# A change to a kernel

A Trainium2 kernel in raw Bass. Each change is traced through the code before it is run; then its result is given, and at the end why.

## The inputs

From the reference program:

~~~python
D_MODEL = 1024
BATCH = 1
SEQ = 512
DEPTH = 1
CHUNK = 64
EPS = 1e-6
SSD_WIDTH = D_MODEL // 2
SSD_HEAD_DIM = 64
SSD_HEADS = SSD_WIDTH // SSD_HEAD_DIM
SSD_GROUPS = 2
SSD_HEADS_PER_GROUP = SSD_HEADS // SSD_GROUPS
SSD_STATE = 128
CONV_WIDTH = 4
SSD_CONV_CH = SSD_WIDTH + 2 * SSD_GROUPS * SSD_STATE
DIFF_WIDTH = D_MODEL - SSD_WIDTH
DIFF_HEADS = 4
DIFF_VDIM = DIFF_WIDTH // DIFF_HEADS
DIFF_QKDIM = DIFF_VDIM // 2
ROPE_DIM = DIFF_QKDIM // 4
ROPE_THETA = 500000.0
Q_BLOCK = 128
QK_COLS = DIFF_HEADS * 2 * DIFF_QKDIM
SPLITS = (SSD_WIDTH,
          SSD_WIDTH + SSD_CONV_CH,
          SSD_WIDTH + SSD_CONV_CH + SSD_HEADS,
          SSD_WIDTH + SSD_CONV_CH + SSD_HEADS + QK_COLS,
          SSD_WIDTH + SSD_CONV_CH + SSD_HEADS + 2 * QK_COLS)
IN_COLS = SPLITS[-1] + DIFF_WIDTH
MIX_WIDTH = SSD_WIDTH + DIFF_WIDTH
PEER_HEADS = 8
N_KEYS = 128
N_EXPERTS = N_KEYS * N_KEYS
PEER_KEY_DIM = 256
PEER_HALF = PEER_KEY_DIM // 2
PEER_TOPK = 16
def setup_inputs(seed: int = 0) -> dict:
    key = jax.random.key(seed)
    ks = jax.random.split(key, 24)
    f32 = jnp.float32
    nrm = lambda k, shape, sc: jax.random.normal(k, shape, f32) * sc
    L = DEPTH
    dt0 = jnp.exp(jax.random.uniform(ks[5], (L, SSD_HEADS), f32) * (math.log(0.1) - math.log(0.001)) + math.log(0.001))
    return {
        'x': nrm(ks[0], (BATCH, SEQ, D_MODEL), 1.0),
        'mix_norm_w': 1.0 + nrm(ks[1], (L, D_MODEL), 0.05),
        'w_in': nrm(ks[2], (L, D_MODEL, IN_COLS), D_MODEL ** -0.5),
        'conv_w': nrm(ks[3], (L, CONV_WIDTH, SSD_CONV_CH), CONV_WIDTH ** -0.5),
        'conv_b': nrm(ks[4], (L, SSD_CONV_CH), 0.02),
        'dt_bias': dt0 + jnp.log(-jnp.expm1(-dt0)),
        'a_log': jnp.log(jax.random.uniform(ks[6], (L, SSD_HEADS), f32, 1.0, 16.0)),
        'd_skip': 1.0 + nrm(ks[7], (L, SSD_HEADS), 0.1),
        'ssd_norm_w': 1.0 + nrm(ks[8], (L, SSD_WIDTH), 0.05),
        'q_norm_w': 1.0 + nrm(ks[9], (L, DIFF_QKDIM), 0.05),
        'k_norm_w': 1.0 + nrm(ks[10], (L, DIFF_QKDIM), 0.05),
        'lambda_q1': nrm(ks[11], (L, DIFF_QKDIM), 0.1),
        'lambda_k1': nrm(ks[12], (L, DIFF_QKDIM), 0.1),
        'lambda_q2': nrm(ks[13], (L, DIFF_QKDIM), 0.1),
        'lambda_k2': nrm(ks[14], (L, DIFF_QKDIM), 0.1),
        'subln_w': 1.0 + nrm(ks[15], (L, DIFF_VDIM), 0.05),
        'w_out': nrm(ks[16], (L, MIX_WIDTH, D_MODEL), MIX_WIDTH ** -0.5),
        'ffn_norm_w': 1.0 + nrm(ks[17], (L, D_MODEL), 0.05),
        'peer_w_q': nrm(ks[18], (L, D_MODEL, PEER_HEADS * PEER_KEY_DIM), D_MODEL ** -0.5),
        'peer_sub_keys': nrm(ks[19], (L, PEER_HEADS, 2, N_KEYS, PEER_HALF), PEER_HALF ** -0.5),
        'peer_u': nrm(ks[20], (L, N_EXPERTS, D_MODEL), D_MODEL ** -0.5),
        'peer_v': nrm(ks[21], (L, N_EXPERTS, D_MODEL), 0.5),
    }
def setup_inputs(seed=0):
    import zlib
    import numpy as np
    out = dict(_drawn_inputs(seed))
    spreads = {}
    factors = {}
    for name, (base, spread) in spreads.items():
        noise = np.random.default_rng([zlib.crc32(name.encode()), seed]).standard_normal(out[name].shape)
        drawn = base * np.exp(spread * noise) if base else spread * noise
        out[name] = __import__('jax').numpy.asarray(drawn.astype(out[name].dtype))
    for name, factor in factors.items():
        out[name] = (out[name] * factor).astype(out[name].dtype)
    return out
~~~

## The kernel

This version passes the check below. Parts that the changes do not touch are left out, as marked.

~~~python
import math
import numpy as np
import concourse.bass as bass
from concourse import mybir
from contextlib import ExitStack
F32 = mybir.dt.float32
I32 = mybir.dt.int32
U32 = mybir.dt.uint32
ALU = mybir.AluOpType
ACT = mybir.ActivationFunctionType
AXX = mybir.AxisListType.X
P = 128
SEQ, DM = 512, 1024
NB = SEQ // P
KC = DM // P
HALF = 512
# ... lines 17 to 19 left out
CB = CONVC // P
DH, QKD, VD = 4, 64, 128
# ... lines 22 to 24 left out
PH, TOPK, NKEY, NEXP = 8, 16, 128, 128 * 128
NSLOT = PH * TOPK
NEG = -3.0e38
NHALFW = 4
RING = 5
# ... lines 30 to 34 left out
NUNIT = HB * NSLOT // UNIT
# ... lines 36 to 38 left out
LATE = 5
# ... lines 40 to 44 left out
C_ID, C_IOTA, C_TRI, C_COS, C_SIN = 0, 128, 256, 384, 384 + NB * RD
NCONST = C_SIN + NB * RD
V_MIX, V_SSD, V_SUB, V_CW, V_CB = 0, 8, 12, 13, 13 + CB * CONVW
V_FIRST = V_CB + CB
V_FFN = V_FIRST + TOPK
NCOLP = V_FFN + KC
COVER = (0, 2, 16), (2, 4, 8), (4, 8, 4), (8, 16, 2)
NCAND = sum((end - first) * n for first, end, n in COVER)
FIRST_OF = [sum((min(a, end) - first) * n for first, end, n in COVER if first < a) for a in range(TOPK)]
def bc(ap, axis, n):
    a = ap.unsqueeze(axis)
    shape = list(a.shape)
    shape[axis] = n
    return a.broadcast_to(shape)
# ... lines 59 to 76 left out
def work_order():
    on = lambda names, b: [(n, b) for n in names.split()]
    many = lambda name, first, end: [(name, i) for i in range(first, end)]
    stream = row_stream()
    place = [0]
    def rows(m):
        out = []
        while place[0] < len(stream) and (m or stream[place[0]][0] not in ("ru", "rv")):
            item = stream[place[0]]
            m -= item[0] in ("ru", "rv")
            out.append(item)
            place[0] += 1
        return out
    place_of_row = lambda: sum(kind in ("ru", "rv") for kind, _ in stream[:place[0]])
    o = many("x", 0, 4) + on("dt", 0) + many("x", 4, 5) + on("dt", 1) + many("cv", 0, 1) + many("x", 5, 6)
    o += many("cv", 1, 2) + many("x", 6, 7) + many("cv", 2, 4) + many("x", 7, 8) + on("acs", 0) + many("cv", 4, 8) + on("hl ea", 0)
    o += on("z", 0) + on("z", 1) + on("D S1 M", 0) + on("q", 0) + on("q", 1) + on("S2", 0) + on("k", 0) + on("S3", 0) + on("D", 1)
    o += on("S1 M", 1) + on("qs q1", 0) + on("k", 1) + on("S2", 1) + on("q2", 0) + on("ks k1", 0) + on("v", 0) + on("S3", 1)
    o += on("k2", 0) + on("v", 1) + many("qt", 0, 4)
    def attention(first, end, after, between):
        out = on("A", first) + on("A", first + 1) + between[:1] + on("c", first) + between[1:]
        for i in range(first, end):
            ended = [0] if i == DH else []
            out += on("B", i)
            for b in ended:
# ... lines 102 to 123 stand in the diff
    after[7] += on("N n2", 1) + on("R0", 0) + on("T", 1) + many("cv", 8, 10) + on("R1 Q", 0) + many("cv", 10, 12)
    after[7] += on("R0", 1) + many("cv", 12, 14) + on("F", 0) + on("R1 Q", 1) + on("U", 0) + on("F", 1) + on("k", 2)
    after[7] += on("U", 1) + on("k", 3)
    o += attention(0, 8, after, on("x", 8))
    def pick(n):
        b, q = n // 4, n % 4
        return many("r", b * PH + 2 * q, b * PH + 2 * q + 2) + on("y yc", n)
    o += many("cv", 14, 16) + many("W", 0, 4) + many("K", 0, 2) + on("ks k1", 1) + many("W", 4, 8) + many("K", 2, 4)
    o += pick(0) + on("z", 2) + on("D", 2) + on("k2", 1) + on("S1", 2) + on("z", 3) + many("qt", 4, 6) + rows(3) + on("M", 2) + rows(6)
    o += on("q", 2) + on("S2", 2) + on("q", 3) + on("S3", 2) + on("D", 3) + rows(4) + on("S1", 3) + rows(2) + on("M", 3) + on("qs q1", 1) + rows(1)
    o += on("v", 2) + on("q2", 1) + on("v", 3) + rows(2) + on("S2", 3) + many("qt", 6, 8) + on("S3", 3) + rows(1)
    at_start = many("W", 8, 9) + rows(2)
    first, second, keys, columns = pick(1)
# ... lines 137 to 147 stand in the diff
    work = []
    for n in (9, 11, 13, 15):
        for q, item in enumerate(many("r", 4 * (n // 2), 4 * (n // 2) + 4)):
            work += [item] + rows(4 - (n >= 13))
            if (n, q) == (13, 1):
                work += on("ws", 2)
        work += on("y", n) + rows(2) + on("yc", n) + rows(1)
        if n in (11, 15):
            work += on("e", n)
    first, second, keys, columns = pick(4)
    work += [first] + on("sel", 0) + rows(9) + on("oh", 0) + [second] + rows(3) + on("oh", 1) + [keys, columns]
    work += rows(1) + on("ws", 3)
    spent, w = 0.0, 0
    for j in range(FIRSTJ):
        o += on("gl", j) if j else []
# ... lines 163 to 168 left out
    for k, j in enumerate(range(FIRSTJ, NKEY)):
        if 0 < g < NGRP - 1:
            o += on("oh", g + 1)
        o += rows(1)
        if k >= 3:
            o += [("gm", n) for n in range(max(0, g - 3), g) if ("gm", n) not in o]
        o += on("gl", j) + on("og", g)
        g += 1
        if k == 2:
            o += on("sel", 1)
        o += on("gw", j - 1)
        o += rows(1 + (k % 4 == 0))
    o += on("gm", NGRP - 1) + on("gw", NKEY - 1)
    first, second, keys, columns = pick(LATE)
    o += rows(2) + [first] + rows(2) + [second] + rows(1) + [keys] + rows(1) + [columns]
    for n in range(LATE + 1, NUNIT):
        first, second, keys, columns = pick(n)
        o += rows(14) + [first] + rows(14) + [second] + rows(12) + [keys] + rows(6) + [columns] + rows(18)
    o += rows(NSLOT * 2 * HB) + many("fin", 0, 2)
    return o
def block_program(nc, x, x_t, w_in, w_dt, w_out, w_q, keys_t, u, u_t, v, rows, ffn_w, cols, consts, out, away, x_kept):
    ctx = ExitStack()
    with ctx:
        def sb(name, shape, dt=F32):
            return ctx.enter_context(nc.sbuf_tensor(name, shape, dt))
        def sem(name):
            return ctx.enter_context(nc.semaphore(name))
        X = sb("X", [P, NB, DM])
        Y = sb("Y", [P, NB, DM])
        T8 = sb("T8", [P, 2, KC, HT])
        BIG = sb("BIG", [P, NKEY * HT])
        place = [0]
        first_of = {}
        def part(n, name=None):
            if name:
                first_of[name] = place[0]
            place[0] += n
            return BIG[:, place[0] - n:place[0]]
        W = part(NHALFW * 4 * HALF).rearrange("p (a n) -> p a n", a=NHALFW)
        XBC = part(CB * (HT + CONVW - 1), "XBC").rearrange("p (c n) -> p c n", c=CB)
# ... lines 209 to 235 left out
        V = part(NB * HALF, "V").rearrange("p (b n) -> p b n", b=NB)
        KT = part(DH * SEQ).rearrange("p (h n) -> p h n", h=DH)
        SCA1 = part(4 * HALF).rearrange("p (a n) -> p a n", a=4)
# ... lines 239 to 243 left out
        CONST = sb("CONST", [P, 2 * P])
        COLS = sb("COLS", [P, NCOLP])
        IDENT = CONST[:, C_ID:C_ID + P]
        IOTA = CONST[:, C_IOTA:C_IOTA + NKEY]
        TRI = TRIC[:, 0:P]
        COS, SIN = TRIC[:, P:P + NB * RD], TRIC[:, P + NB * RD:P + 2 * NB * RD]
        SS = sb("SS", [P, 8 * NB])
        DT = sb("DT", [P, NB, NH])
        DTS = sb("DTS", [P, 6, NB * NH])
        DA = sb("DA", [P, NB, NH])
        ACS = sb("ACS", [P, NB, 2 * NH])
        EACS = sb("EACS", [P, NB, NH])
        DTE = sb("DTE", [P, NB, NH])
        CD = sb("CD", [P, NB, NH])
# ... lines 258 to 263 left out
        SUMS = sb("SUMS", [P, DH * NB, 2])
        RS = sb("RS", [P, 3, DH])
        NSQ = sb("NSQ", [P, NB, NG + DH])
# ... lines 267 to 272 left out
        WC = sb("WC", [P, 8])
        G = sb("G", [P, NB, NSLOT])
# ... lines 275 to 280 left out
        def pick_space(kind):
            nh = 4 if kind == 2 else 2
            m, place = (KT3[:, :, :].rearrange("p a n -> p (a n)") if kind == 1 else SCR[:, 0:1152]), [0]
            def part(n):
                place[0] += n
                return m[:, place[0] - n:place[0]]
            oh = KT3[:, :, :].rearrange("p a n -> p (a n)") if kind == 2 else part(HALF)
# ... lines 288 to 295 stand in the diff
                    part(nh * TOPK).rearrange("p (h k) -> p h k", k=TOPK))
        KEYS_A = Q2F[:, 0:PH * NKEY].rearrange("p (a n) -> p a n", n=NKEY)
        KEYS = Y[:, HB:NB, :].rearrange("p b (a n) -> p (b a) n", n=NKEY)
        ONEHOT = X[:, HB:NB, :].rearrange("p q (a i k) -> p q a i k", a=2, i=NTOK)
        STREAM = [T8[:, 0, 0:4, :].rearrange("p c n -> p (c n)"), T8[:, 0, 4:8, :].rearrange("p c n -> p (c n)"),
                  Y[:, HB, :], Y[:, HB + 1, :]]
        NS = len(STREAM)
        def u_place(j):
            return X[:, j, :] if j in (2, 3) else STREAM[j % NS]
        BANKS = ctx.enter_context(nc.psum_tensor("BANKS", [P, 8, HALF], F32))
        PS = [BANKS[:, i, :] for i in range(8)]
        ld_x = [sem(f"ld_x{i}") for i in range(NB)]
        xw_done, sq_v, f_act = sem("xw_done"), sem("sq_v"), sem("f_act")
        ld_t, ld_cols, diag_ready, scale_full = [sem("ld_t0"), sem("ld_t1")], sem("ld_cols"), sem("diag_ready"), sem("scale_full")
        ld_t_upper, w_first = sem("ld_t_upper"), sem("w_first")
        ld_id, ld_par, ld_fw, ld_keys, ones_set = (sem(n) for n in ("ld_id", "ld_par", "ld_fw", "ld_keys", "ones_set"))
        w_full = [sem(f"w_full{i}") for i in range(NHALFW)]
        sq_done, rs_half, rs_done, y_ready, t_full, t_done = (sem(n) for n in (
            "sq_done", "rs_half", "rs_done", "y_ready", "t_full", "t_done"))
        proj_full, proj_free, fill_full, fill_done, conv_done, xc_done, halo_done = (sem(n) for n in (
            "proj_full", "proj_free", "fill_full", "fill_done", "conv_done", "xc_done", "halo_done"))
        dt_step, dt_act, da_ready = sem("dt_step"), sem("dt_act"), sem("da_ready")
        dab_ready, ssd_in, ssd_in_free, seg_full, seg_ready, seg_exp = (sem(n) for n in (
            "dab_ready", "ssd_in", "ssd_in_free", "seg_full", "seg_ready", "seg_exp"))
        m_ready, xdt_ready, y_full, yoff_full, st_full, y_free, st_ready, y_sq = (sem(n) for n in (
            "m_ready", "xdt_ready", "y_full", "yoff_full", "st_full", "y_free", "st_ready", "y_sq"))
        qk_ready, qk_sq = sem("qk_ready"), sem("qk_sq")
        ut_full, ut_done = sem("ut_full"), sem("ut_done")
        sc_full, mx_ready, exp_done, at_ready, att_full, att_done, pv_full, o_sq = (sem(n) for n in (
            "sc_full", "mx_ready", "exp_done", "at_ready", "att_full", "att_done", "pv_full", "o_sq"))
        yrs_half, yrs_done = sem("yrs_half"), sem("yrs_done")
        res_full, res_free = sem("res_full"), sem("res_free")
        q2_full, q2_done, ks_full, ks_done = (sem(n) for n in ("q2_full", "q2_done", "ks_full", "ks_done"))
        chosen, g_raw, g_exp, idx_ready = (sem(n) for n in ("chosen", "g_raw", "g_exp", "idx_ready"))
        ld_upper = sem("ld_upper")
        t_late, dense_keys, n_half, f_half = sem("t_late"), sem("dense_keys"), sem("n_half"), sem("f_half")
        used, h_ready, gelu_done = sem("used"), sem("h_ready"), sem("gelu_done")
        row_in = [sem(f"row_in{i}") for i in range(RING + MORE)]
        sel_ready, selt_full, selt_done = sem("sel_ready"), sem("selt_full"), sem("selt_done")
        oh_i, oh_abs, oh_ja, gb_full, gm_done, gc_done, gw_done = (sem(n) for n in (
            "oh_i", "oh_abs", "oh_ja", "gb_full", "gm_done", "gc_done", "gw_done"))
# ... lines 337 to 343 stand in the diff
        JOB = {s: n for s, n in nth(("x", "dt", "acs", "z", "q", "k", "v", "qt")).items()}
        fills = [s for s in JOB if s[0] == "x" and s[1] >= CB]
        JOB = {s: n for n, s in enumerate(s for s in JOB if s not in fills)}
        NORMS, TURNS, ROOTS = nth(("N", "F")), nth(("T",)), nth(("q1", "k1", "N"))
        SQUARES, RES = nth(("qs", "ks")), nth(("R0", "R1"))
        ROWSEQ = nth(("ru", "rv"))
        KW, JS, done = {}, {}, [0, 0]
        for step, i in ORDER:
# ... lines 352 to 359 left out
        kind_of = lambda n: 2 if n >= NUNIT else int(n >= LATE)
# ... lines 361 to 364 left out
        POS = {s: i for i, s in enumerate(ORDER)}
        rows_until = lambda step: sum(s[0] in ("ru", "rv") for s in ORDER[:POS[step]])
        FIRST_V = rows_until(("gm", NGRP - 1))
        def spaces():
            in_use = {"K": RING + 3, "ST": RING + 3, "QT": RING + 4, "SEG": RING + 5, "PP": RING + 5, "V": RING + 6}
            def opened(step, name, at, guard, end):
                first = RING + at // DM if name == "XBC" else rows_until(step) + in_use[name] + 1
                return first_of[name] + at, first, guard, end
            tile = lambda name, at: ("gl", min(FIRSTJ, (first_of[name] + at) // HT - 1))
            early = [
                [(("cv", 15), "XBC", 0, (conv_done, 2 * CB))], [(("cv", 15), "XBC", DM, (conv_done, 2 * CB))],
                [(("qt", 5), "K", 0, (proj_full, JOB[("qt", 5)] + 1))], [(("S3", 3), "ST", 0, (y_free, 3 * NB))],
                [(("A", 15), "QT", 0, (sc_full, 32))], [(("C", 15), "SEG", 0, (pv_full, 16))],
                [(("B", 15), "PP", 0, (att_full, 16))], [(("B", 15), "PP", DM, (att_full, 16))]]
# ... lines 379 to 385 left out
        def ring_places():
            free, found, count, last_in = list(range(RING)), [], [0] * (RING + MORE), {}
            left, now, opened = [list(sp) for sp in SPACES], [None] * MORE, {}
            for s, step in enumerate(ROWSEQ):
                for m in range(MORE):
                    if now[m] and POS[step] > POS[now[m][3]]:
# ... lines 392 to 407 left out
        PLACES = ring_places()
# ... lines 409 to 414 left out
        def row_place(s):
            k, _, _, at, _ = PLACES[s]
# ... lines 417 to 446 left out
        def _(sp):
            def load(b):
                sp.dma_start(X[:, b, :], x[b * P:(b + 1) * P, :]).then_inc(ld_x[b], 16)
            def load_tile(n, mat):
                for half in range(2):
                    s = (2 * n + half) % NHALFW
                    sp.dma_start(W[:, s, :], mat[half]).then_inc(w_full[s], 16)
            sp.dma_start(COLS[:], cols).then_inc(ld_cols, 16)
            sp.dma_start(T8[:, 0, 0:4], x_t[:, 0, 0:4]).then_inc(ld_t[0], 16)
            sp.dma_start(W[:, 0, 0:2 * HALF], tiles[0][0][:, 0:2 * HALF]).then_inc(w_first, 16)
            sp.dma_start(T8[:, 0, 4:8], x_t[:, 0, 4:8]).then_inc(ld_t_upper, 16)
            sp.dma_start(W[:, 0, 2 * HALF:], tiles[0][0][:, 2 * HALF:]).then_inc(w_full[0], 16)
            sp.dma_start(W[:, 1, :], tiles[0][1]).then_inc(w_full[1], 16)
            load(2)
            load(3)
            sp.dma_start(CONST[:], consts[:, 0:2 * P]).then_inc(ld_id, 16)
# ... lines 463 to 465 left out
            sp.dma_start(ROWS, rows).then_inc(ld_par, 16)
            for n, mat in enumerate(tiles):
# ... lines 468 to 475 left out
                if n == 18:
                    sp.wait_ge(yoff_full, NB - 1)
# ... lines 478 to 481 left out
                if n in (22, 23):
                    sp.wait_ge(ut_full, 2 * NB - 2 * (n == 22))
                    part = slice((n - 22) * PH, (n - 21) * PH)
                    sp.dma_start(KEYS[:, part, :], keys_t[:, part, :]).then_inc(ld_keys if n == 22 else ld_upper, 16)
# ... lines 486 to 489 left out
            sp.dma_start(x_kept, X[:, HB:NB, :].rearrange("p b n -> p (b n)")).then_inc(x_away, 16)
            for j in range(NKEY):
                if j in (2, 3):
                    sp.wait_ge(x_away, 16)
# ... lines 494 to 502 left out
            for j in range(NKEY):
                if j < NS:
                    sp.wait_ge(hd_full, NKEY - (NKEY - 1 - j) % NS)
                else:
# ... lines 507 to 510 left out
                    if j == 2 * NS:
                        sp.wait_ge(gb_full, NGRP)
                        sp.wait_ge(x_away, 16)
                        sp.dma_start(X[:, HB:NB, :].rearrange("p b n -> p (b n)"), x_kept).then_inc(x_back, 16)
                    sp.wait_ge(vd_full, j - NS + 1)
                sp.dma_start(STREAM[j % NS], v_j[j]).then_inc(v_in[j % NS], 16)
            def store_block(b):
                sp.wait_ge(used, ROWSEQ[("rv", (b + 1) * NSLOT - 1)] + 1)
                sp.dma_start(out[b * P:(b + 1) * P, :], X[:, b, :]).then_inc(stored, 16)
            def store_half(b, n):
                sp.wait_ge(out_ready, 2 * (b - HB) + n + 1)
                part = slice(n * HALF, (n + 1) * HALF)
                sp.dma_start(out[b * P:(b + 1) * P, part], X[:, b, part]).then_inc(stored, 16)
            store_block(0)
# ... lines 525 to 532 stand in the diff
            tile = [0]
            read_by = [(y_free, 6), (y_free, 6)]
            def bank_01(c, signal, count):
                pe.wait_ge(*read_by[c])
                read_by[c] = (signal, count)
                return PS[c]
            def transpose_block(kind, b):
                for c in range(2):
# ... lines 541 to 546 left out
                    if T_BANK(kind, b):
                        pe.wait_ge(exp_done, 16 * (b // 2 + 1))
# ... lines 549 to 670 left out
            def scores(i):
# ... lines 672 to 674 left out
                if i >= 2:
                    pe.wait_ge(exp_done, 2 * (i - 1))
                for j in range(2):
# ... lines 678 to 680 left out
                    last.then_inc(sc_full, 1)
# ... lines 682 to 703 left out
            for step, i in ORDER:
# ... lines 705 to 742 left out
                elif step in ("z", "q", "k", "v"):
                    if i % 2 == 0:
                        n = weights_in()
                    if (step, i) == ("k", 2):
                        pe.wait_ge(exp_done, 16)
# ... lines 748 to 795 left out
                elif step == "gl":
                    if i == 0:
                        pe.wait_ge(y_ready, y_count(1, NB - 1))
# ... lines 799 to 862 left out
        def _(act):
# ... lines 864 to 874 left out
            for b in (2, 3):
                act.wait_ge(ld_x[b], 16)
                nc.scalar.activation(Y[:, b, :], X[:, b, :], ACT.Square, accum_out=SS[:, b:b + 1]).then_inc(sq_done, 1)
# ... lines 878 to 880 left out
            def drain_bank(dst, func=ACT.Copy, view=None, scale=1.0):
# ... lines 882 to 885 left out
                nc.scalar.activation(dst, src, func, scale=scale).then_inc(proj_free, 1)
            for step, i in ORDER:
                if step == "x":
# ... lines 889 to 894 left out
                    else:
                        act.wait_ge(halo_done, 1)
                        act.wait_ge(fill_full, i - CB + 1)
                        nc.scalar.activation(dst, PS[i % 2][:, 0:HT], ACT.Copy).then_inc(fill_done, 1)
                elif step == "cv":
                    act.wait_ge(conv_done, i + 1)
                    nc.scalar.activation(XC[:, i % CB, :], XC[:, i % CB, :], ACT.Silu,
                                         bias=COLS[:, V_CB + i % CB:V_CB + i % CB + 1]).then_inc(xc_done, 1)
                elif step == "dt" and i == 0:
                    drain_bank(DTT, view=lambda t: t[0:NH, :])
                elif step == "dt":
                    drain_bank(DT[:, :, :].rearrange("p b h -> p (b h)"), view=lambda t: t[:, 0:NB * NH])
                    act.wait_ge(dt_step, 1)
                    nc.scalar.activation(DTS[:, 1], DTS[:, 0], ACT.Exp, scale=-1.0).then_inc(dt_act, 1)
# ... lines 909 to 913 left out
                elif step == "acs":
                    drain_bank(ACS[:, :, :].rearrange("p b h -> p (b h)"), view=lambda t: t[:, 0:NB * 2 * NH])
# ... lines 916 to 932 left out
                elif step == "S1":
# ... lines 934 to 937 left out
                    nc.scalar.activation(XS, PS[0][:, :], ACT.Copy).then_inc(ssd_in_free, 1)
                    act.wait_ge(ssd_in, 2 * i + 2)
                    nc.scalar.activation(BM, PS[1][:, 0:NG * P], ACT.Copy).then_inc(ssd_in_free, 1)
                    for g in range(NG):
                        act.wait_ge(seg_full, i * NG + g + 1)
                        for h in range(HPG):
                            hh = g * HPG + h
                            last = nc.scalar.activation(SEG[:, g, h * P:(h + 1) * P], PS[2 + g][:, h * P:(h + 1) * P],
                                                        ACT.Relu, bias=ACS[:, i, hh:hh + 1], scale=-1.0)
                        last.then_inc(seg_ready, 1)
                        act.wait_ge(seg_ready, i * NG + g + 1)
                        nc.scalar.activation(SEG[:, g, :], SEG[:, g, :], ACT.Exp, scale=-1.0).then_inc(seg_exp, 1)
# ... lines 950 to 958 left out
                        last = [t for t, m in SQUARES.items() if m == n - 1][0]
                        act.wait_ge(yrs_half, ROOTS[(last[0][0] + "1", last[1])] + 1)
                    for b in range(2):
                        nc.scalar.activation(SQ[:, b, :], src[:, b, :], ACT.Square).then_inc(qk_sq, 1)
                elif step == "qt":
                    half, dst, b = i // 4, (QT, KT)[(i // 2 + i // 4) % 2], i % 2
# ... lines 965 to 970 stand in the diff
                    if i >= 2:
                        act.wait_ge(att_full, i - 1)
                    for j in range(2):
                        nc.scalar.activation(PP[:, i % 2, j, 0:P * (b + 1)], PS[4 + 2 * (i % 2) + j][:, 0:P * (b + 1)],
                                             ACT.Exp, bias=NMX[:, i % 2, j:j + 1],
                                             accum_out=SUMS[:, i, j:j + 1]).then_inc(exp_done, 1)
                elif step == "B":
                    b = i // DH
# ... lines 979 to 981 left out
                    nc.scalar.activation(AT[:, 0:P * (b + 1)], PS[3][:, 0:P * (b + 1)], ACT.Copy)\
                        .then_inc(att_done, 1)
                elif step == "nq":
                    act.wait_ge(pv_full, DH * (i + 1))
                    for h in range(DH):
                        nc.scalar.activation(TMP[:, 1, h * P:(h + 1) * P], PS[v_bank(i)][:, h * P:(h + 1) * P], ACT.Square,
                                             accum_out=NSQ[:, i, NG + h:NG + h + 1]).then_inc(o_sq, 1)
                elif step == "N":
                    act.wait_ge(yrs_half, ROOTS[(step, i)] + 1)
                    nc.scalar.activation(NSQ[:, i, :], NSQ[:, i, :], ACT.Sqrt).then_inc(yrs_done, 1)
                elif step == "n2":
                    act.wait_ge(yrs_done, ROOTS[("N", i)] + 1)
                    for g in range(NG):
                        y = Y[:, i, g * 256:(g + 1) * 256]
                        last = nc.scalar.activation(y, y, ACT.Copy, scale=NSQ[:, i, g:g + 1])
                    last.then_inc(n_half, 1)
                elif step == "T":
                    act.wait_ge(t_full, t_count(i) + 2)
                    for k in range(4):
                        last = nc.scalar.activation(T8[:, i // 2, 4 + k, i % 2 * P:(i % 2 + 1) * P],
                                                    PS[0 if i == 2 else T_BANK(1, i) + 1][:, k * P:(k + 1) * P], ACT.Copy,
                                                    scale=WC[:, 4 + k:5 + k])
                    last.then_inc(t_late, 1)
                elif step == "Q":
                    act.wait_ge(res_free, RES[("R1", i)] + 1)
                    act.wait_ge(t_full, t_count(i) + 2)
                    nc.scalar.activation(Y[:, i, :], X[:, i, :], ACT.Square,
                                         accum_out=SS[:, i:i + 1]).then_inc(sq_done, 1)
                elif step == "U":
                    for c in range(2):
                        act.wait_ge(ut_full, 2 * i + c + 1)
                        if i < HB:
                            last = nc.scalar.activation(T8[:, 0, 4 * c:4 * c + 4, i % 2 * P:(i % 2 + 1) * P],
                                                        PS[c][:, :].rearrange("p (i n) -> p i n", n=P), ACT.Copy)
                        else:
                            for k in range(4):
                                w = V_FFN + 4 * c + k
                                last = nc.scalar.activation(T8[:, 1, 4 * c + k, i % 2 * P:(i % 2 + 1) * P],
                                                            PS[T_BANK(2, i) + c][:, k * P:(k + 1) * P], ACT.Copy,
                                                            scale=COLS[:, w:w + 1])
                        last.then_inc(ut_done, 1)
                elif step == "F":
                    act.wait_ge(rs_half, 3 + i)
                    nc.scalar.activation(SS[:, i:i + 1], SS[:, i:i + 1], ACT.Sqrt).then_inc(rs_done, 1)
                    if i >= HB:
                        act.wait_ge(rs_done, 3 + i)
                        for c in range(2):
                            part = slice(c * HALF, (c + 1) * HALF)
                            nc.scalar.activation(Y[:, i, part], X[:, i, part], ACT.Copy, scale=SS[:, i:i + 1])\
                                .then_inc(f_act, 1)
                elif step == "W":
# ... lines 1033 to 1037 left out
                    nc.scalar.activation(Q2[:, q_at(i // (2 * PH), i % (2 * PH)), :], PS[w_bank(i)][:, 0:HT], ACT.Copy).then_inc(q2_done, 1)
                elif step == "K":
                    act.wait_ge(ks_full, i + 1)
                    nc.scalar.activation(SC[i // 8 * 2 + i % 2][:, i % 8 // 2, :], PS[i % 2][:, :], ACT.Copy)\
# ... lines 1042 to 1060 left out
                elif step == "gm" and JS[i] < NKEY:
# ... lines 1062 to 1068 left out
                    nc.scalar.activation(HBUF[:, JS[i]:NKEY, i * NTOK:(i + 1) * NTOK],
                                         PS[4 + i % 4].rearrange("p (j t) -> p j t", t=NTOK)[:, JS[i]:NKEY, :],
                                         ACT.Copy).then_inc(gc_done, 1)
                elif step == "sel":
                    act.wait_ge(selt_full, i + 1)
                    act.wait_ge(dense_keys, len(DENSE))
                    nc.scalar.activation(KT3[:, 0:3, i * P:(i + 1) * P],
                                         PS[4 + 3 * i][:, 0:3 * P].rearrange("p (a n) -> p a n", a=3), ACT.Copy)\
                        .then_inc(selt_done, 1)
                    nc.scalar.activation(KT3[:, 3, i * P:(i + 1) * P], PS[4 + 3 * i][:, 2 * P:3 * P], ACT.Copy,
                                         scale=-1.0).then_inc(selt_done, 1)
                elif step == "oh":
                    if i == 0:
                        act.wait_ge(selt_done, 2)
                        act.wait_ge(x_away, 16)
                    elif i >= 2:
                        act.wait_ge(gb_full, i - 1)
                    for k in range(ACT_FROM[i % 2], NTOK):
                        t = i * NTOK + k
                        nc.scalar.activation(ONEHOT[:, i % 2, 1, k, :], IOTA, ACT.Abs, bias=KT3[:, 1, t:t + 1],
                                             scale=-1.0).then_inc(oh_abs, 1)
                    for k in range(ACT_FROM[i % 2], NTOK):
                        t = i * NTOK + k
                        act.wait_ge(oh_abs, abs_count(i) + k - ACT_FROM[i % 2] + 1)
# ... lines 1093 to 1098 stand in the diff
            def link(ins):
                seq[0] += 1
                ins.then_inc(dve_seq, 1)
                dve.wait_ge(dve_seq, seq[0])
            tt, ts, stt = nc.vector.tensor_tensor, nc.vector.tensor_scalar, nc.vector.scalar_tensor_tensor
            def inverse_mean(dst, src, n):
                link(ts(dst, src, 1.0 / n, EPS, ALU.mult, ALU.add))
                return nc.vector.reciprocal(dst, dst)
            def evacuate_transposes(b):
                dve.wait_ge(t_full, t_count(b) + 1)
                src = PS[2 if b == 2 else T_BANK(1, b)][:, :].rearrange("p (i n) -> p i n", n=P)
                tt(T8[:, b // 2, 0:4, b % 2 * P:(b % 2 + 1) * P], src, bc(WC[:, 0:4], 2, P), ALU.mult).then_inc(t_done, 1)
# ... lines 1111 to 1113 left out
            for c in (0, 4):
                if c:
                    dve.wait_ge(ld_t_upper, 16)
                part = T8[:, 0, c:c + 4, :]
                last = tt(SQT[:, c:c + 4, :], part, part, ALU.mult)
# ... lines 1119 to 1121 left out
            for half in range(2):
# ... lines 1123 to 1132 left out
                if half:
                    for b in range(2):
                        ts(DIAG[:, b, :], IDENT, SS[:, 2 + b:3 + b], None, ALU.mult).then_inc(diag_ready, 1)
                    dve.wait_ge(ld_t[1], 16)
                    dve.wait_ge(scale_full, 2)
                for c in range(KC):
# ... lines 1139 to 1144 left out
                    stt(T8[:, half, c, :], T8[:, half, c, :], COLS[:, V_MIX + c:V_MIX + c + 1],
                        PS[1][:, 0:HT] if half else NORM0, ALU.mult, ALU.mult).then_inc(t_done, 1)
            dve.wait_ge(ld_par, 48)
            nc.vector.tensor_copy(WC[:, 0:4], COLS[:, V_SSD:V_SSD + 4])
            link(ts(WC[:, 4:8], COLS[:, V_SUB:V_SUB + 1].broadcast_to([P, 4]), 1.0 - LAMBDA_INIT, None, ALU.mult))
# ... lines 1150 to 1154 left out
            ts(DTS[:, 2], DTS[:, 1], 1.0, None, ALU.add).then_inc(dt_step, 1)
# ... lines 1156 to 1164 left out
            stt(DA[:, :, :], DT[:, :, :], -1.0, bc(AH[:, :], 1, NB), ALU.mult, ALU.mult).then_inc(da_ready, 1)
# ... lines 1166 to 1196 left out
            def norm_and_rotate(src, col, root, first, half):
                nw = ROWS[:, col:col + QKD]
                dve.wait_ge(yrs_done, root + 1)
                for b in range(2):
# ... lines 1201 to 1213 left out
                    dve.wait_ge(qk_ready, first + b + 1)
            def ssd_steps(b):
                if b:
                    dve.wait_ge(seg_full, NG * b)
                nc.vector.tensor_copy(DAB[:, :, :], bc(DA[:, b, :], 2, P)).then_inc(dab_ready, 1)
            def ssd_first(b):
# ... lines 1220 to 1222 left out
                tt(CBM[:, :, :], PS[1][:, NG * P:2 * NG * P].rearrange("p (g n) -> p g n", n=P),
                   bc(TRI, 1, NG), ALU.mult).then_inc(ssd_in_free, 1)
                dve.wait_ge(ssd_in_free, 3 * b + 3)
                tt(hd3(XDT), hd3(XS), bc(DT[:, b, :], 2, HD), ALU.mult).then_inc(xdt_ready, 1)
                dve.wait_ge(xdt_ready, 2 * b + 1)
                if b < NB - 1:
                    dve.wait_ge(dt_act, 6)
                    tt(hd3(XDTE), hd3(XDT), bc(DTE[:, b, :], 2, HD), ALU.mult).then_inc(xdt_ready, 1)
            def ssd_weighted(b):
                for g in range(NG):
                    dve.wait_ge(seg_exp, NG * b + g + 1)
                    m = SEG[:, g, :].rearrange("p (h n) -> p h n", n=P)
                    tt(m, m, bc(CBM[:, g, :], 1, HPG), ALU.mult).then_inc(m_ready, 1)
            def ssd_second(b):
                y = Y[:, b, 0:SSDW]
                link(tt(hd3(y), hd3(XS), bc(ROWS[:, R_D:R_D + NH], 2, HD), ALU.mult))
# ... lines 1239 to 1241 left out
                if b:
                    dve.wait_ge(yoff_full, b)
                    link(tt(hd3(TMP[:, 0, :]), hd3(PS[2][:, :]), bc(EACS[:, b, :], 2, HD), ALU.mult))
# ... lines 1245 to 1248 left out
            def ssd_third(b):
                if b < NB - 1:
# ... lines 1251 to 1253 left out
                    else:
                        link(tt(hd3(ST), hd3(ST), bc(CD[:, b, :], 2, HD), ALU.mult))
# ... lines 1256 to 1260 left out
            def top16(rows):
                for vals, values, places in rows:
                    last = nc.vector.max(values[:, 0:8], vals)
                link(last)
                for vals, values, places in rows:
                    nc.vector.max_index(places[:, 0:8], values[:, 0:8], vals)
                for vals, values, places in rows:
                    last = nc.vector.match_replace(vals, values[:, 0:8], vals, NEG)
                link(last)
                for vals, values, places in rows:
                    last = nc.vector.max(values[:, 8:16], vals)
                link(last)
                for vals, values, places in rows:
                    last = nc.vector.max_index(places[:, 8:16], values[:, 8:16], vals)
# ... lines 1275 to 1281 stand in the diff
                sc = (SC_BACK if kind_of(n) == 1 else SC[b]).rearrange("p a (i n) -> p (a i) n", n=NKEY)
                top16([(sc[:, 2 * h + j, :], TOPV[:, j, :], TOPI[:, h % POS.shape[1], j, :]) for j in range(2)])\
                    .then_inc(chosen, 1)
                dve.wait_ge(chosen, CHOSEN[("r", b * PH + h)] + 1)
                for first, end, n in COVER:
                    cand = CAND[:, FIRST_OF[first]:FIRST_OF[first] + (end - first) * n]
                    last = tt(cand.rearrange("p (a c) -> p a c", c=n), bc(TOPV[:, 0, first:end], 2, n),
                              bc(TOPV[:, 1, 0:n], 1, end - first), ALU.add)
                link(last)
                h %= POS.shape[1]
# ... lines 1292 to 1306 stand in the diff
                    last.then_inc(g_raw, 1)
# ... lines 1308 to 1329 stand in the diff
                    dve.wait_ge(dense_keys, DENSE[("y", n)] + 1)
                else:
                    link(last)
                    stt(IDX[:, b, q * UNIT:(q + 1) * UNIT], isel[:, 0, :], float(NKEY), isel[:, 1, :],
                        ALU.mult, ALU.add).then_inc(idx_ready, 1)
            def softmax_of(g, n, at):
                g3 = g.rearrange("p (h k) -> p h k", k=TOPK)
                link(nc.vector.reduce_sum(SMALL[:, at:at + n], g3, AXX))
                link(nc.vector.reciprocal(SMALL[:, at:at + n], SMALL[:, at:at + n]))
                return tt(g3, g3, bc(SMALL[:, at:at + n], 2, TOPK), ALU.mult)
            def onehots(g):
# ... lines 1341 to 1344 left out
                if g == 0:
                    dve.wait_ge(x_away, 16)
                t0 = g * NTOK
                for k in range(ACT_FROM[g % 2]):
                    ts(ONEHOT[:, g % 2, 1, k, :], IOTA, KT3[:, 1, t0 + k:t0 + k + 1], KT3[:, 2, t0 + k:t0 + k + 1],
                       ALU.is_equal, ALU.mult)
                tt(ONEHOT[:, g % 2, 0, :, :], bc(IOTA, 1, NTOK), bc(KT3[:, 0, t0:t0 + NTOK], 2, NKEY),
                   ALU.is_equal).then_inc(oh_i, 1)
            for step, i in ORDER:
                b = i // DH
# ... lines 1355 to 1360 left out
                elif step == "ea":
                    dve.wait_ge(proj_free, drained("acs", 0))
                    tt(DTE[:, :, :], ACS[:, :, NH:2 * NH], ACS[:, :, 0:NH], ALU.subtract).then_inc(dt_step, 1)
# ... lines 1364 to 1373 left out
                elif step == "q1":
                    head_squares("q", i)
                elif step == "k1":
                    head_squares("k", i)
                elif step == "q2":
                    norm_and_rotate(Q, R_QN, ROOTS[("q1", i)], 6 * i, i)
                elif step == "k2":
# ... lines 1381 to 1388 stand in the diff
                    dve.wait_ge(mx_ready, i + 1)
                elif step == "c":
                    n = P * (b + 1)
                    dve.wait_ge(exp_done, 2 * i + 2)
                    link(nc.vector.reciprocal(RS[:, 2, 0:1], SUMS[:, i, 1:2]))
                    link(stt(RS[:, 2, 0:1], SUMS[:, i, 0:1], LAM[:, 4:5], RS[:, 2, 0:1], ALU.mult, ALU.mult))
                    stt(PP[:, i % 2, 0, 0:n], PP[:, i % 2, 1, 0:n], RS[:, 2, 0:1], PP[:, i % 2, 0, 0:n],
                        ALU.mult, ALU.add).then_inc(at_ready, 1)
                    dve.wait_ge(at_ready, i + 1)
                elif step == "N":
                    dve.wait_ge(pv_full, DH * (i + 1))
                    link(nc.vector.reciprocal(RS[:, 0, :], SUMS[:, i * DH:(i + 1) * DH, 0]))
                    link(stt(RS[:, 1, :], RS[:, 0, :], 256.0 / VD, RS[:, 0, :], ALU.mult, ALU.mult))
                    dve.wait_ge(y_sq, NG * (i + 1))
                    dve.wait_ge(o_sq, DH * (i + 1))
                    link(tt(NSQ[:, i, NG:], NSQ[:, i, NG:], RS[:, 1, :], ALU.mult))
                    inverse_mean(NSQ[:, i, :], NSQ[:, i, :], 256).then_inc(yrs_half, 1)
                elif step == "n2":
                    dve.wait_ge(yrs_done, ROOTS[("N", i)] + 1)
                    link(tt(RS[:, 1, :], RS[:, 0, :], NSQ[:, i, NG:], ALU.mult))
                    tt(Y[:, i, SSDW:DM].rearrange("p (h d) -> p h d", d=VD),
                       PS[v_bank(i)][:, :].rearrange("p (h d) -> p h d", d=VD), bc(RS[:, 1, :], 2, VD),
# ... lines 1411 to 1414 left out
                elif step in ("R0", "R1"):
# ... lines 1416 to 1419 left out
                    xb = X[:, i, c0 * HALF:(c0 + 1) * HALF]
                    tt(xb, xb, PS[RES[(step, i)] % 2][:, :], ALU.add).then_inc(res_free, 1)
                elif step == "F":
# ... lines 1423 to 1428 left out
                    for c, signal in enumerate((f_half, y_ready)):
                        part = slice(c * HALF, (c + 1) * HALF)
                        stt(Y[:, i, part], X[:, i, part], SS[:, i:i + 1], FW[:, part], ALU.mult, ALU.mult)\
# ... lines 1432 to 1475 left out
                elif step == "fin":
                    dve.wait_ge(x_back, 16)
                    for n in range(2):
                        dve.wait_ge(acc_full, 2 * i + n + 1)
                        xb = X[:, HB + i, n * HALF:(n + 1) * HALF]
                        tt(xb, xb, PS[4 + 2 * i + n][:, :], ALU.add).then_inc(out_ready, 1)
        @block.gpsimd
        def _(pool):
            ROWS_IN_ORDER = list(ROWSEQ)
            def fetch(s):
# ... lines 1486 to 1489 left out
                k, fill, last_user, _, guard = PLACES[s]
# ... lines 1491 to 1498 left out
def kernel(**inputs):
# ... lines 1500 to 1503 left out
    rows = np.concatenate([vec(n) for n in ("dt_bias", "a_log", "d_skip", "q_norm_w", "k_norm_w",
# ... lines 1505 to 1537 left out
~~~

## The check

Each version is built for the chip and then run in the instruction-level simulator with its race detector on. The run must end, and the outputs must be finite and agree with the reference within bounds. A version can fail by a data race, a semaphore race, a deadlock, NaN or inf, wrong values, a read of memory that it has not written, or a refusal by the build. The simulator fills memory that was never written with NaN and refuses most reads of bytes that still belong to an earlier tile. The race detector takes semaphore waits and drains, with what follows from them, as order. Queue order serves between TensorE's matmuls and transposes, except in the row-tile case below; on another engine it does not order a compute instruction's write after an earlier compute instruction's read, whatever the distance. It also counts as data races, when nothing orders them, two engines on one PSUM bank and 32-partition quadrant, reads included; two matmuls from different row tiles of one tiling mode into one bank and quadrant; and two Pool instructions in which different Q7 cores both read or both write the same 16 partitions, the cores being counted from each operand's start partition. A wait on an engine's compute instruction covers its earlier compute instructions. Most reads of SBUF or PSUM bytes last written under another tensor's name are refused, padding included.

## Change 1, to the kernel above

~~~diff
--- before.py
+++ after.py
@@ -102,22 +102,36 @@
                 out += on("N", b)
             if i + 2 < end:
                 out += on("A", i + 2)
-            late = [2] if i + 3 == NB * DH else []
-            then = after.get(i, [])
-            if late:
-                out += then[:1]
-                then = then[1:]
-            for b in late:
-                out += on("N", b)
             if i + 1 < end:
                 out += on("c", i + 1)
-            for b in ended + late:
+            for b in ended:
                 out += on("n2", b)
-            ahead = ended or i in (6, 14, 15)
+            then = after.get(i, [])
+            ahead = ended or i == 6
             out += then[:1] + on("C", i) if ahead else on("C", i)
             if (i + 1) % DH == 0:
                 out += on("nq", i // DH)
             out += then[1:] if ahead else then
+        return out
+    def second_attention(first, end, after, between):
+        out = on("m A", first) + on("m A", first + 1) + between[:1] + on("c", first) + between[1:]
+        for i in range(first, end):
+            out += on("B", i)
+            if i + 1 < end:
+                out += on("c", i + 1)
+            if i + 2 < end:
+                out += on("m A", i + 2)
+            then = after.get(i, [])
+            if i == 13:
+                out += then[:1] + on("N", 2) + then[1:2] + on("n2", 2) + on("C", i) + then[2:]
+            elif i > 13:
+                out += then[:1] + on("C", i)
+                out += on("nq", i // DH) if i == 15 else []
+                out += then[1:]
+            else:
+                out += on("C", i)
+                out += on("nq", i // DH) if i == 11 else []
+                out += then
         return out
     after = {i: many("x", 9 + i, min(10 + i, 16)) for i in range(8)}
     after[4] += on("T", 0)
@@ -137,11 +151,11 @@
     between = {9: [first], 10: [second], 11: [keys], 12: [columns] + rows(1)}
     after = {}
     for i in range(8, 16):
-        after[i] = many("W", i + 1, min(i + 2, 16)) + (between[i] if i in between else rows({8: 3, 13: 3, 14: 1, 15: 0}[i]))
+        after[i] = many("W", i + 1, min(i + 2, 16)) + (between[i] if i in between else rows({8: 3, 13: 1, 14: 3, 15: 0}[i]))
     after[15] = on("T", 2)
     after[15] += rows(2) + on("N n2", 3) + rows(2) + on("R0", 2) + on("T", 3) + rows(4) + on("R0", 3) + rows(5) + on("R1 Q", 2)
     after[15] += rows(4) + on("F", 2) + rows(1) + on("R1 Q", 3) + many("K", 4, 6) + on("U", 2) + on("F", 3) + many("K", 6, 8) + on("U", 3) + rows(7)
-    o += attention(8, 16, after, at_start)
+    o += second_attention(8, 16, after, at_start)
     o += many("W", 16, 20) + many("K", 8, 10) + pick(2) + rows(7) + many("W", 20, 24) + many("K", 10, 12)
     o += rows(12) + many("W", 24, 28) + many("K", 12, 14) + pick(3) + rows(9) + many("W", 28, 32) + on("gl", 0) + many("K", 14, 16)
     cost = {"r": 4.9, "y": 4.6, "yc": 4.0, "ru": 1.22, "rv": 1.25, "e": 0.0, "hg": 0.0, "H": 0.2, "w": 0.6, "ws": 1.0, "sel": 0.0, "oh": 1.0}
@@ -288,8 +302,6 @@
             cand = oh[:, 416:416 + NCAND] if kind == 1 else part(NCAND)
             return (oh, cand, part(64 * (kind < 2)).rearrange("p (j k) -> p j k", j=2),
                     part(nh * TOPK).rearrange("p (h k) -> p h k", k=TOPK),
-                    part(2 * nh * TOPK).rearrange("p (h j k) -> p h j k", j=2, k=TOPK),
-                    part(2 * nh * TOPK).rearrange("p (j k) -> p j k", j=2),
                     part(nh * TOPK).bitcast(U32).rearrange("p (h k) -> p h k", k=TOPK),
                     part(2 * nh * TOPK).bitcast(U32).rearrange("p (h j k) -> p h j k", j=2, k=TOPK),
                     part(5 * nh * TOPK).bitcast(U32).rearrange("p (j k) -> p j k", j=5),
@@ -337,7 +349,7 @@
         u_in, v_in = [sem(f"u_in{i}") for i in range(NS)], [sem(f"v_in{i}") for i in range(NS)]
         hd_full, ge_done, vd_full, acc_full = sem("hd_full"), sem("ge_done"), sem("vd_full"), sem("acc_full")
         out_ready, stored, sc_away, sc_back = (sem(n) for n in ("out_ready", "stored", "sc_away", "sc_back"))
-        x_away, x_back = sem("x_away"), sem("x_back")
+        x_away, x_back, masked = sem("x_away"), sem("x_back"), sem("masked")
         dve_seq, lam_step, lam_act = sem("dve_seq"), sem("lam_step"), sem("lam_act")
         ORDER = work_order()
         nth = lambda names: {s: i for i, s in enumerate(s for s in ORDER if s[0] in names)}
@@ -525,8 +537,6 @@
             store_block(1)
             store_half(2, 0)
             store_half(2, 1)
-            store_half(3, 0)
-            store_half(3, 1)
             sp.wait_ge(stored, 16 * (HB + 2 * HB))
         @block.tensor
         def _(pe):
@@ -965,6 +975,14 @@
                     at = (b if dst is QT else 2 * half + b) * P
                     drain_bank(dst[:, :, at:at + P], view=lambda t: t[:, :].rearrange("p (h n) -> p h n", n=P),
                                scale=QKD ** -0.5 if dst is QT else 1.0)
+                elif step == "m":
+                    b = i // DH
+                    act.wait_ge(sc_full, 2 * i + 2)
+                    if i >= 2:
+                        act.wait_ge(exp_done, 2 * (i - 1))
+                    maps = BANKS[0:64, 4 + 2 * (i % 2):6 + 2 * (i % 2), b * P + 64:(b + 1) * P]
+                    nc.scalar.activation(maps, CONST[0:64, 0:P].rearrange("p (j n) -> p j n", j=2), ACT.Copy,
+                                         scale=0.0, bias=NEG).then_inc(masked, 1)
                 elif step == "A":
                     b = i // DH
                     act.wait_ge(mx_ready, i + 1)
@@ -1093,6 +1111,10 @@
                         last = nc.scalar.activation(ONEHOT[:, i % 2, 1, k, :], ONEHOT[:, i % 2, 1, k, :], ACT.Relu,
                                                     bias=KT3[:, 2, t:t + 1], scale=KT3[:, 3, t:t + 1])
                     last.then_inc(oh_ja, 1)
+            for n in range(2):
+                act.wait_ge(out_ready, 3 + n)
+                part = slice(n * HALF, (n + 1) * HALF)
+                nc.scalar.dma_start(out[(NB - 1) * P:NB * P, part], X[:, NB - 1, part]).then_inc(stored, 16)
         @block.vector
         def _(dve):
             seq = [0]
@@ -1275,7 +1297,7 @@
                 return last
             def choose(b, h):
                 n = b * (PH // 2) + h // 2
-                _, CAND, _, TOPS, _, _, POS, TOPI, _, _ = pick_space(kind_of(n))
+                _, CAND, _, TOPS, POS, TOPI, _, _ = pick_space(kind_of(n))
                 if kind_of(n) == 1:
                     dve.wait_ge(sc_back, 16)
                 dve.wait_ge(ks_done, b // 2 * 8 + h // 2 * 2 + b % 2 + 1)
@@ -1292,15 +1314,15 @@
                 link(top16([(CAND, TOPS[:, h, :], POS[:, h, :])]))
             def choice_space(n):
                 b, q = n // 4, n % 4
-                OH, _, ISELU, TOPS, TOPIF, PABF, POS, TOPI, PAB, STEP = pick_space(kind_of(n))
+                OH, _, ISELU, TOPS, POS, TOPI, PAB, STEP = pick_space(kind_of(n))
                 nh = POS.shape[1]
                 to = slice((q + 1) * UNIT - nh * TOPK, (q + 1) * UNIT)
                 isel = ISELU if b < HB else ISELS[:, b - HB, :, to]
                 oh = OH.rearrange("p (k c) -> p k c", c=TOPK)
                 o4 = OH.rearrange("p (h k c) -> p h k c", h=nh, c=TOPK)
-                return b, q, nh, to, isel, oh, o4, TOPS, TOPIF, PABF, POS, TOPI, PAB, STEP
+                return b, q, nh, to, isel, oh, o4, TOPS, POS, TOPI, PAB, STEP
             def rows_of_choice(n):
-                b, q, nh, to, isel, oh, o4, TOPS, TOPIF, PABF, POS, TOPI, PAB, STEP = choice_space(n)
+                b, q, nh, to, isel, oh, o4, TOPS, POS, TOPI, PAB, STEP = choice_space(n)
                 g = G[:, b, to].rearrange("p (h k) -> p h k", k=TOPK)
                 last = tt(g, TOPS[:, :, :], TOPS[:, :, 0:1].broadcast_to([P, nh, TOPK]), ALU.subtract)
                 if n in RAW:
@@ -1308,22 +1330,19 @@
                 pos = POS[:, :, :].rearrange("p h k -> p (h k)")
                 for m, (first, _, c) in enumerate(COVER[1:]):
                     ts(PAB[:, m, :], pos, FIRST_OF[first], c, ALU.is_lt, ALU.mult)
-                nc.vector.tensor_copy(PABF[:, 0, :], pos)
                 nc.vector.tensor_copy(STEP[:, :, 0:1], TOPI[:, :, 0, 0:1])
-                link(nc.vector.tensor_copy(TOPIF[:, :, :, :], TOPI[:, :, :, :]))
-                tt(STEP[:, :, 1:TOPK], TOPIF[:, :, 0, 1:TOPK], TOPIF[:, :, 0, 0:TOPK - 1], ALU.subtract)
+                tt(STEP[:, :, 1:TOPK], TOPI[:, :, 0, 1:TOPK], TOPI[:, :, 0, 0:TOPK - 1], ALU.subtract)
                 tt(PAB[:, 0, :], PAB[:, 0, :], PAB[:, 1, :], ALU.bitwise_or)
                 link(ts(PAB[:, 2, :], PAB[:, 2, :], 1, None, ALU.bitwise_or))
                 tt(PAB[:, 3, :], PAB[:, 0, :], PAB[:, 2, :], ALU.bitwise_or)
-                link(tt(oh, bc(PABF[:, 0, :], 2, TOPK), bc(COLS[:, V_FIRST:V_FIRST + TOPK], 1, nh * TOPK), ALU.is_ge))
+                link(tt(oh, bc(pos, 2, TOPK), bc(COLS[:, V_FIRST:V_FIRST + TOPK], 1, nh * TOPK), ALU.is_ge))
                 tt(PAB[:, 4, :], pos, PAB[:, 3, :], ALU.bitwise_and)
                 link(tt(o4, o4, bc(STEP[:, :, :], 2, TOPK), ALU.mult))
-                nc.vector.tensor_copy(PABF[:, 1, :], PAB[:, 4, :])
                 link(nc.vector.reduce_sum(isel[:, 0, :], oh, AXX))
             def columns_of_choice(n):
-                b, q, nh, to, isel, oh, o4, TOPS, TOPIF, PABF, POS, TOPI, PAB, STEP = choice_space(n)
-                link(tt(oh, bc(IOTA[:, 0:TOPK], 1, nh * TOPK), bc(PABF[:, 1, :], 2, TOPK), ALU.is_equal))
-                link(tt(o4, o4, bc(TOPIF[:, :, 1, :], 2, TOPK), ALU.mult))
+                b, q, nh, to, isel, oh, o4, TOPS, POS, TOPI, PAB, STEP = choice_space(n)
+                link(tt(oh, bc(IOTA[:, 0:TOPK], 1, nh * TOPK), bc(PAB[:, 4, :], 2, TOPK), ALU.is_equal))
+                link(tt(o4, o4, bc(TOPI[:, :, 1, :], 2, TOPK), ALU.mult))
                 last = nc.vector.reduce_sum(isel[:, 1, :], oh, AXX)
                 if b >= HB:
                     last.then_inc(dense_keys, 1)
@@ -1381,8 +1400,11 @@
                     norm_and_rotate(K, R_KN, ROOTS[("k1", i)], 2 + 2 * i, i)
                 elif step == "A":
                     maps = BANKS[:, 4 + 2 * (i % 2):6 + 2 * (i % 2), :]
-                    dve.wait_ge(sc_full, 2 * i + 2)
-                    link(nc.vector.memset(maps[0:64, :, b * P + 64:(b + 1) * P], NEG))
+                    if i < 2 * DH:
+                        dve.wait_ge(sc_full, 2 * i + 2)
+                        link(nc.vector.memset(maps[0:64, :, b * P + 64:(b + 1) * P], NEG))
+                    else:
+                        dve.wait_ge(masked, i - 2 * DH + 1)
                     if i >= 2:
                         dve.wait_ge(exp_done, 2 * (i - 1))
                     nc.vector.reduce_max(NMX[:, i % 2, :], maps[:, :, 0:P * (b + 1)], AXX, negate=True).then_inc(mx_ready, 1)
~~~

### Trace

1. The diff, hunk by hunk.
   - Hunk 1: `attention` loses its `late` branch. The new `second_attention` emits `m` before each `A`, puts `c(i+1)` ahead of `A(i+2)`, and places `N 2` and `n2 2` at i=13.
   - Hunk 2: the `rows` counts change from 13:3, 14:1 to 13:1, 14:3, and the second call uses the new function.
   - Hunk 3: `pick_space` drops two fp32 parts (TOPIF, PABF).
   - Hunk 4: new semaphore `masked`.
   - Hunks 5 and 7: the stores of block 3 move from SP to the ACT queue, with `out_ready` and `stored`.
   - Hunk 6: ACT step `m` writes NEG into PSUM banks 4-7.
   - Hunks 8 and 9: unpacking changes, the copies into TOPIF and PABF go, and TOPI, `pos` and PAB are read as uint32.
   - Hunk 10: DVE step `A` waits on `masked` for i>=8.

2. Order of steps. For the first attention `i + 3 == 16` never held, so removing `late` alters nothing there; `ended` is still [0] at i=4 and `ahead` still covers 4 and 6. For i=8 the second one gives `m8 A8 m9 A9 W8 c8 rows(2) B8 c9 m10 A10 C8`. For i=13 it gives `B13 c14 m15 A15 W14 N2 row n2 C13`. For i=15, `then` starts with `T 2`, then `C15`, `nq 3`, and the rest. `N 2` waits `pv_full` 12, met by C8 to C11, and `o_sq` 12, met by `nq 2` at i=11. Both come earlier, so no circle arises.

3. Rows. The totals for i=13 and 14 are 3+1=4 before and 1+3=4 after. `rows` takes trailing non-row items itself, so `rows(0)` at i=15 yields nothing to lose when `after[15]` is overwritten. `rows_until(("A",15))` still counts up to i=12, and `rows_until(("B",15))` still counts all four. The opening points of the ring spaces stand.

4. Can `m` block? At i=8 ACT waits `sc_full` 18 and `exp_done` 14. PE's `scores(8)` waits `exp_done` 14, produced by A0 to A6. At i=10 the waits are `sc_full` 22 and `exp_done` 18, produced by A8 before B8. At i=15 they are `sc_full` 32 and `exp_done` 28, through A13. DVE `A(15)` then waits `masked` 8, the eighth `m`. ACT reaches its own `A(15)` only after `m15`, and that waits `mx_ready` 16. `c14` on DVE waits `exp_done` 30, from A14, which precedes it. No cycle.

5. Does `m` collide in PSUM? For i=10 it writes banks 4 and 5, partitions 0-63, columns 320-383 (b=2). PE's writes there are behind `sc_full` 22. The prior ACT read (A8) is behind `exp_done` 18, and DVE's reduce of map 8 came before `mx_ready` 9, on which A8 waited. DVE reads map 10 only after `masked` 3. Every pair is ordered by a wait.

6. Operands of `m`. Output [64, 2, 64] fp32 and input `CONST[0:64, 0:P]` viewed as [64, 2, 64] match. The input is the finite identity, so scale 0 and bias NEG give -3.0e38, following the affine form the Trainium skill gives in "ScalarE: Activation LUTs". The identity was loaded under `ld_id`. DVE used it for DIAG long before, and ACT has since waited on `mx_ready`, which follows that use. How the builder encodes a float bias on Copy is not printed.

7. The stores. `fin` gives `out_ready` 1 and 2 for block 2, then 3 and 4 for block 3. ACT waits 3 and 4 in order. `stored` receives two blocks and four halves, 6*16=96, which is exactly `16 * (HB + 2 * HB)` with HB=2. Only the full total is waited for, so the mixed queues do not matter.

8. The smaller `pick_space` only lowers the offsets of later parts. All ten unpack positions become eight at all three sites. STEP stays the last part and TOPS keeps its index. The new inputs are uint32: the VectorE page of the Trainium skill says the arithmetic is fp32 internally, exact below 2^24. Values up to 127 and signed differences into fp32 STEP are therefore right. `bc(PAB[:, 4, :], 2, TOPK)` against IOTA compares small integers exactly.

9. What did the removed copies carry? The old text had `link(nc.vector.tensor_copy(TOPIF[...], TOPI[...]))`. `link` increments `dve_seq` and makes DVE wait for it. That wait covered the earlier `ts(PAB[:, m, :], ...)` for m=0, 1, 2 as well as the copies.

10. The new sequence is: `ts` into PAB[0], `ts` into PAB[1], `ts` into PAB[2], `tensor_copy(STEP[:, :, 0:1], ...)`, `tt(STEP[:, :, 1:TOPK], TOPI, TOPI)`, then `tt(PAB[:, 0, :], PAB[:, 0, :], PAB[:, 1, :], ALU.bitwise_or)`. Does any wait stand between the writes of PAB[0] and PAB[1] and their read? The hunk prints these lines without a gap, and the first `link` comes one line later, around `ts(PAB[:, 2, :], PAB[:, 2, :], 1, None, ALU.bitwise_or)`. That instruction itself reads PAB[2], also written by an unlinked `ts`. The `RAW` branch is a `then_inc` before the writes and does not help.

11. Could queue order close it? The Trainium skill, under the DRAIN section of VectorE, says the drain does not make a same-engine read-after-write safe. It also says one intervening op removed the staleness in measurement. So silicon values might come out right here, with three instructions between the write of PAB[1] and its read, and two between PAB[2] and its read. The detector, however, takes waits and drains as order, and none is present. One counterweight is in `top16`: `max_index` reads `vals` and `match_replace` then writes them unlinked in passing code. That is a write after a read, not a read of fresh data. Printed DVE chains otherwise put a wait between producer and consumer.

12. Later users: `tt(PAB[:, 3, :], ...)` stands after the link on PAB[2], which covers PAB[0]. `tt(o4, o4, STEP)` stands after a link too. PAB[4] is covered by `link(tt(o4...))` before the columns step. TOPI was settled by `chosen` for each head. Only the reads in step 10 are open.

13. Forecast: the mask move, the reorder and the stores hold, since `masked`, `exp_done` and the `stored` total of 96 close them. The read of PAB[0], PAB[1] and PAB[2] straight after their unlinked writes is met in the first `y` step, on every schedule, because no increment or wait lies between. An unordered pair of accesses in SBUF is the expected first failure, with some doubt over how strictly same-engine distance is treated.

Verdict before the run: it fails with a data race (chance of passing: 30 in 100).

### Result

The version failed with a data race.

~~~text
RaceCondition: Single-core race (core 0)
READ(BIG) without proper synchronization with prior op WRITE(BIG) which is DVE instruction #291, but this READ is only synchronized with DVE instructions through #289.
Prior Instruction I-7193 : DVE TensorScalarPtr out=[dt.uint32@BIG_set+31760:[[32768, 128], [1, 32]]] in=[dt.uint32@BIG_set+31664:[[32768, 128], [1, 32]], 32, 8] op0=AluOpType.is_lt reverse0=False op1=AluOpType.mult reverse1=False apply_transpose=False is_tensor_scalar_addr=False is_scalar_tensor_tensor=False is_tensor_tensor_scan=False negate_second_output=False 
Current Instruction I-7198 : DVE TensorTensor out=[dt.uint32@BIG_set+31760:[[32768, 128], [1, 32]]] in=[dt.uint32@BIG_set+31760:[[32768, 128], [1, 32]], dt.uint32@BIG_set+31792:[[32768, 128], [1, 32]]] op=AluOpType.bitwise_or 
~~~

## Trying a fix

Step 10 found it: I-7193, DVE #291, writes PAB[0] at offset 31760 with 32 and 8; I-7198 reads it and PAB[1] at 31792, synchronized only through #289. A wait is needed between; linking the second STEP write covers all three PAB writes.

~~~diff
--- before.py
+++ after.py
@@ -1332,5 +1332,5 @@
                     ts(PAB[:, m, :], pos, FIRST_OF[first], c, ALU.is_lt, ALU.mult)
                 nc.vector.tensor_copy(STEP[:, :, 0:1], TOPI[:, :, 0, 0:1])
-                tt(STEP[:, :, 1:TOPK], TOPI[:, :, 0, 1:TOPK], TOPI[:, :, 0, 0:TOPK - 1], ALU.subtract)
+                link(tt(STEP[:, :, 1:TOPK], TOPI[:, :, 0, 1:TOPK], TOPI[:, :, 0, 0:TOPK - 1], ALU.subtract))
                 tt(PAB[:, 0, :], PAB[:, 0, :], PAB[:, 1, :], ALU.bitwise_or)
                 link(ts(PAB[:, 2, :], PAB[:, 2, :], 1, None, ALU.bitwise_or))
~~~

The link follows all three PAB writes and precedes the first read of any, so both bitwise_or reads are ordered; the later PAB[3], PAB[4], oh and STEP reads already stand behind links. dve_seq counts itself, and no space moves. The remaining risk is a fault hidden behind this one: the first y step precedes the second attention, so the masks, the new places of N 2 and n2 2 and the moved stores may not have been reached. Chance of passing: 83 in 100.

The patched version passed the check.

The pass confirms that one wait orders the `bitwise_or` reads after the three `PAB` writes, and that no second fault stopped the simulated run; the patched version was not run on a chip. It is a cure and keeps the change whole. The masks, the reorder and the moved stores passed only together, so no hunk is proven alone.

## Why change 1 failed

The check takes waits and drains as order, and a wait on an engine's compute instruction covers its earlier compute instructions. Before the change, the wait in `link(nc.vector.tensor_copy(TOPIF[...], TOPI[...]))` ordered the three `PAB` writes before the first reads of `PAB`. The change removed that wait with the copy and put no other before those reads. The VectorE page of the Trainium skill agrees that the DRAIN does not make such a read safe, but measured that one intervening op removed the staleness; with three or more between here, harm on a chip is unclear.

The trace in hindsight. The forecast was right, and by the true cause. Steps 9 and 10 decided it.

False in step 1: "Hunks 8 and 9" for the unpacking and the removed copies, which are hunks 8, 9 and 10; "Hunk 10: DVE step `A`", which is hunk 11.

False in step 8: "at all three sites". The tuple of `pick_space` is unpacked at two printed sites, `choose` and `choice_space`. The `choice_space` tuple goes from 14 names to 12.

False in step 11: "two between PAB[2] and its read". Three stand between: the STEP copy, the STEP subtraction and the first OR.

The failing run settles the doubt in step 11: the detector does not take same-engine distance as order for this read. The patched version's pass bears out the forecast that the mask move, the reorder and the stores hold together under this check.

To carry over. When a change removes a linked Vector instruction as redundant, list every earlier unlinked write that its wait also covered, and check that a wait or a drain still stands between each such write and every later read of its bytes.
